# A change to a kernel

A Trainium2 kernel in raw Bass. Each change is traced through the code before it is run; then its result is given, and at the end why.

## The inputs

From the reference program:

~~~python
D_MODEL = 1024
BATCH = 1
SEQ = 1024
DEPTH = 2
HEAD_DIM = 64
ATTN_HEADS = 8
ATTN_KV_HEADS = 2
ATTN_GROUP = ATTN_HEADS // ATTN_KV_HEADS
WINDOW = 128
ATTN_BLOCK = 128
ROPE_THETA = 10000.0
RET_HEADS = 4
RET_DK = 64
RET_DV = 64
RET_CHUNK = 128
GLA_HEADS = 4
GLA_DK = 32
GLA_DV = 64
GLA_CHUNK = 64
GLA_GATE_RANK = 16
GLA_GATE_NORMALIZER = 16.0
EPS = 1e-6
ATTN_W = ATTN_HEADS * HEAD_DIM
RET_W = RET_HEADS * RET_DV
GLA_W = GLA_HEADS * GLA_DV
D_MIX = ATTN_W + RET_W + GLA_W
IN_SIZES = (
    ATTN_HEADS * HEAD_DIM, ATTN_KV_HEADS * HEAD_DIM, ATTN_KV_HEADS * HEAD_DIM, ATTN_W,
    RET_HEADS * RET_DK, RET_HEADS * RET_DK, RET_HEADS * RET_DV, RET_W,
    GLA_HEADS * GLA_DK, GLA_HEADS * GLA_DK, GLA_HEADS * GLA_DV, GLA_W,
    GLA_GATE_RANK,
)
D_IN = sum(IN_SIZES)
IN_SPLITS = [int(s) for s in np.cumsum(IN_SIZES)[:-1]]
CTX_LEN = 256
GRID_W = 64
ATTN_WIDTH = D_MODEL // 2
SGU_WIDTH = D_MODEL // 4
FOURIER_WIDTH = D_MODEL // 4
SGU_HEAD_DIM = 64
def setup_inputs(seed=0):
    out = dict(first_inputs(seed))
    for name, value in second_inputs(seed + 1).items():
        if name != "x":
            out[name + "_2"] = value
    return out
def setup_inputs(seed=0):
    import zlib
    import numpy as np
    out = dict(_drawn_inputs(seed))
    spreads = {}
    factors = {'b_mod': 2.882,
     'pre_norm_gain': 3.61,
     'post_norm_gain': 6.476,
     'attn_sinks': 8.0,
     'gla_gate_b': 8.0,
     'gla_norm_gain': 8.0,
     'g_pre_mix_2': 3.226,
     'sink_2': 64.0,
     'b_sgu_2': 39.45,
     'g_sgu_2': 63.909,
     'g_mix_2': 2.868,
     'g_post_mix_2': 2.831,
     'g_pre_ff_2': 2.906,
     'g_post_ff_2': 2.858}
    for name, (base, spread) in spreads.items():
        noise = np.random.default_rng([zlib.crc32(name.encode()), seed]).standard_normal(out[name].shape)
        drawn = base * np.exp(spread * noise) if base else spread * noise
        out[name] = __import__('jax').numpy.asarray(drawn.astype(out[name].dtype))
    for name, factor in factors.items():
        out[name] = (out[name] * factor).astype(out[name].dtype)
    return out
~~~

## The kernel

This version passes the check below. Parts that the changes do not touch are left out, as marked.

~~~python
from contextlib import ExitStack
from functools import partial
import numpy as np
import concourse.bass as bass
from concourse import mybir
F32 = mybir.dt.float32
F32R = mybir.dt.float32r
BF16 = mybir.dt.bfloat16
I32 = mybir.dt.int32
U8 = mybir.dt.uint8
ALU = mybir.AluOpType
ACT = mybir.ActivationFunctionType
AX_X = mybir.AxisListType.X
P = 128
D = 1024
KB = D // P
SEQ = 1024
W = 512
NB = SEQ // W
NT = W // P
DEPTH = 2
UNITS = DEPTH * NB
EPS = 1e-6
GQ, GK, GV, RQ, RV, RK, AK, AQ, AV, GATE1, OUT1, CH1 = 0, 1, 2, 4, 6, 8, 10, 11, 15, 16, 24, 32
ROPED = [4, 5, 8, 9, 10, 11, 12, 13, 14]
ROPE1 = len(ROPED)
GATE_RANK = 16
LEVELS = 7
ATT_SCALE = 64 ** -0.5
HEAD_PAIRS = [0, 4, 1, 5, 2, 6, 3, 7]
LOGIT_AT, DIAG_AT = 4, 6
LEVEL_AT = [8, 9, 10, 11, 12, 14, 16]
FINAL_AT = [18, 19, 20, 21, 22]
RET_AT = [23, 24, 25, 26, 27]
SCORE_AT = [30 + 2 * j for j in range(8)]
TURN_AT = [33 + 2 * j for j in range(8)]
VALUE_AT = [35 + 2 * j for j in range(7)] + [48]
ROPE_AT = [2 * c + 3 for c in ROPED]
V_AT = 34
HEAD_SUM_AT = [30, 31, 38, 39]
HEAD_ORDER = [2, 3, 0, 1]
MIX_ORDER = [6, 4, 5, 7, 0, 1, 2, 3]
CTX = 256
GRID_W = 64
TOKENS = SEQ + CTX
VEC = 3
MOD1, MOD2 = 3 * KB, 6 * KB
MODS = DEPTH * (MOD1 + MOD2)
MOD_FIRST = 2 * KB
MOD_GROUP = 4
MOD_RING = 4
V2, K2, GV2, U2, Q2, F2 = 0, 1, 2, 4, 6, 10
IN2 = 12
FF_GROUPS = 4
FF_CH = 8
FF2 = FF_GROUPS * 2 * FF_CH
CH2 = IN2 + KB + FF2
DFT = 16
A1, B1, G1, A2, B2, G2 = range(0, 48, 8)
C_A, C_B, C_G, C_GB, C_GN, C_ONE, C_SINK = 0, 8, 16, 24, 25, 26, 32
NCOL1 = 40
class Sig:
    def __init__(self, sem, per=0, start=0):
        self.sem, self.per, self.start = sem, per, start
    def after(self, it, n):
        if isinstance(it, int):
            return self.sem, self.start + it * self.per + n
        return self.sem, it * self.per + (self.start + n)
    @property
    def one(self):
        return self.sem, 1
class Chain:
    def __init__(self, eng, sem):
        self.eng, self.sem, self.base, self.n = eng, sem, 0, 0
        self.reg, self.per, self.trips = 0, 0, 1
    def enter(self, reg, trips, per):
        self.base, self.n = self.base + self.n, 0
        self.reg, self.per, self.trips = reg, per, trips
    def leave(self):
        assert self.n == self.per, (self.n, self.per)
        self.base, self.n = self.base + self.per * self.trips, 0
        self.reg, self.per, self.trips = 0, 0, 1
    def link(self, ins):
        self.n += 1
        ins.then_inc(self.sem, 1)
        value = self.base + self.n
        self.eng.wait_ge(self.sem, value if isinstance(self.reg, int) else self.reg * self.per + value)
def constants():
    f = np.float32
    c = {}
    c["ident"] = np.eye(P, dtype=f)
    c["ones"] = np.ones((P, P), f)
    half = np.arange(P) // 64
    c["vector_rows"] = (np.arange(P)[:, None] % 32 == np.arange(VEC)[None, :]).astype(f)
    c["ones64"] = (half[:, None] == half[None, :]).astype(f)
    inv_a = (10000.0 ** (-np.arange(0, 64, 2, dtype=np.float64) / 64)).astype(f)
    steps = np.arange(32, dtype=f) * f(1 / 31)
    steps[-1] = 1
    inv_r = f(1) / np.power(10000.0, steps.astype(np.float64)).astype(f)
    turned = np.where(np.arange(P) % 64 < 32, -1, 1).astype(f)
    c["inv_freq"] = np.stack([np.tile(inv_a, 4) * turned, np.tile(inv_r, 4) * turned], 1)
    i, j = np.arange(P)[:, None], np.arange(2 * P)[None, :]
    rel = i + P - j
    ok = (rel >= 0) & (rel < P)
    c["mask1"] = np.stack([np.where(ok & (j >= P), 0, -1e30), np.where(ok, 0, -1e30)], 1).astype(f)
    log_g = np.log(1.0 - 2.0 ** (-5.0 - np.arange(4)))
    idx = np.arange(P, dtype=np.float64)
    diff = idx[None, :] - idx[:, None]
    dm = np.where(diff >= 0, np.exp(log_g[:, None, None] * np.maximum(diff, 0)), 0) * 64 ** -0.5
    c["ret_mask"] = dm.transpose(1, 0, 2).astype(f)
    qd = np.exp(log_g[:, None] * (idx + 1))
    c["ret_qdecay"] = np.stack([qd[2 * n + half] for n in range(2)], 1).astype(f)
    kd = np.exp(log_g[:, None] * (P - 1 - idx)) * 64 ** -0.5
    c["ret_kdecay"] = np.repeat(kd.T, 64, axis=1).astype(f)
    c["ret_cdecay"] = np.stack([np.exp(log_g * P)[2 * n + half] for n in range(2)], 1).astype(f)
    c["gla_heads"] = (np.arange(P)[:, None] // 32 == np.arange(256)[None, :] // 64).astype(f)
    m = np.zeros((P, LEVELS, P), np.uint8)
    a = np.arange(P)
    for lv in range(LEVELS):
        s = 64 >> lv
        m[:, lv] = (a[:, None] // s % 2 == 0) & (a[None, :] // s == a[:, None] // s + 1)
    c["gla_mask"] = m
    inv = (10000.0 ** (-np.arange(16, dtype=np.float64) / 16)).astype(f)
    tok = np.arange(SEQ)
    row, column = (tok // GRID_W).astype(f), (tok % GRID_W).astype(f)
    ang = np.concatenate([inv[:, None] * row[None], inv[:, None] * column[None]])
    ang = np.tile(ang, (4, 1)).astype(np.float64)
    c["rope2"] = np.stack([np.cos(ang), np.sin(ang) * turned[:, None]], 1).astype(f)
    i, j = np.arange(P)[:, None], np.arange(3 * P)[None, :] - P
    band = np.abs(j - i) <= P
    c["mask2"] = np.stack([np.where(ok, 0, -1e30) for ok in (band & (j >= 0), band, band & (j < P))], 1).astype(f)
    w = 2 * np.pi * np.outer(np.arange(64), np.arange(64)) / 64
    two = np.kron(np.eye(2), np.ones((64, 64)))
    c["dft_dims"] = (np.concatenate([np.tile(np.cos(w), (2, 2)) * two, np.tile(np.sin(w), (2, 2)) * two], 1) / 256).astype(f)
    w = 2 * np.pi * (np.outer(np.arange(SEQ), np.arange(SEQ)) % SEQ) / SEQ
    c["dft_tokens"] = np.stack([chunked(v.astype(f)).reshape(-1, 2, P, SEQ) for v in (np.cos(w), -np.sin(w))], 1)\
        .reshape(-1, P, SEQ)
    w = 2 * np.pi * (np.outer(np.arange(CTX), np.arange(CTX)) % CTX) / CTX
    both = np.stack([2 * np.cos(w), -2 * np.sin(w)])
    c["dft_ctx"] = both.reshape(2, 2, P, CTX).transpose(2, 0, 1, 3).astype(f)
    return c
TWO_PI = 2 * np.pi
C1 = 6.28125
C2 = 0.0019350051879882812
C3 = TWO_PI - C1 - C2
MAGIC = 12582912.0
PI_IN = 3.1415925
def mod_products(nc, bank, at, cact, ring, slot):
    for k in range(KB):
        j = k % 4
        last = nc.tensor.matmul(bank[32 * j:32 * j + 32, at:at + P], cact[:, k, :], ring[:, slot, k * P:(k + 1) * P],
                                start=(k < 4), stop=(k >= 4))
    return last
def load_and_modulate(nc, t, a, sem):
    groups = MOD_FIRST // MOD_GROUP
    with ExitStack() as ctx:
        def sb(name, shape, dt=F32):
            return ctx.enter_context(nc.sbuf_tensor(name, shape, dt))
        ring = sb("first_ring", [P, MOD_FIRST, D])
        pos_f, ang, turns, arg = sb("pos_f", [P, SEQ]), sb("ang", [P, SEQ]), sb("turns", [P, SEQ]), sb("arg", [P, 4, SEQ])
        pos_i = arg[:, 3, :].bitcast(I32)
        cvec, inv, sinks = sb("cvec", [P, KB, VEC]), sb("inv", [P, 2]), sb("sinks", [P, DEPTH, 8])
        mask_f, ga_raw = sb("mask_f", [P, 2, 2 * P]), sb("ga_raw", [P, DEPTH, P])
        row = sb("first_row", [P, 2, MOD_GROUP * P])
        psR = [ctx.enter_context(nc.psum_tensor(f"psR{n}", [P, 512], F32)) for n in range(2)]
        psM = ctx.enter_context(nc.psum_tensor("psM", [P, 512], F32))
        vec_in, pos_in, bias_in, small_in = sem("vec_in"), sem("pos_in"), sem("bias_in"), sem("small_in")
        chunk_in = [sem(f"mod_chunk_in{n}") for n in range(groups)]
        cact_ready, args_ready, sines = sem("cact_ready"), sem("args_ready"), sem("sines")
        summed, row_ready, turned = sem("first_summed"), sem("first_row_ready"), sem("mod_turned_first")
        ga_high = sem("ga_high")
        block = ctx.enter_context(nc.Block())
        @block.sync
        def _(sp):
            sp.dma_start(cvec[:], a["c"]).then_inc(vec_in, 16)
            sp.dma_start(t["vector_rows"][:], a["vector_rows"]).then_inc(vec_in, 16)
            for m in range(MOD_GROUP):
                sp.dma_start(ring[:, m, :], a["w_mod"][m]).then_inc(chunk_in[0], 16)
            sp.dma_start(pos_i, a["positions"]).then_inc(pos_in, 16)
            sp.dma_start(inv[:], a["inv_freq"]).then_inc(pos_in, 16)
            for m in range(MOD_GROUP, MOD_FIRST):
                sp.dma_start(ring[:, m, :], a["w_mod"][m]).then_inc(chunk_in[m // MOD_GROUP], 16)
            for m in range(MOD_RING):
                sp.dma_start(t["mod_ring"][:, m, :], a["w_mod"][MOD_FIRST + m]).then_inc(t["mod_in"][m], 16)
            for n in range(4):
                sp.wait_ge(sines, n + 1)
                for b in range(NB):
                    sp.dma_start(t["rope_tables"][b, :, n, :], arg[:, n, b * W:(b + 1) * W]).then_inc(t["rope_saved"], 16)
            sp.wait_ge(t["rope_saved"], 16 * 4 * NB)
        @block.scalar
        def _(act):
            act.dma_start(t["x"][:, :, 0:W], a["x"][:, :, 0:W]).then_inc(t["x_in"], 16)
            for dst, name in ((t["mod_bias"], "b_mod"), (t["gains1"], "gains1")):
                act.dma_start(dst[:], a[name]).then_inc(bias_in, 16)
            for dst, name in ((sinks, "sinks1"), (mask_f, "mask1"), (ga_raw, "w1_gate")):
                act.dma_start(dst[:], a[name]).then_inc(small_in, 16)
            for name in CONSTS1:
                act.dma_start(t[name][:], a[name]).then_inc(t["const_in"], 16)
            act.dma_start(t["x"][:, :, W:], a["x"][:, :, W:]).then_inc(t["x_in"], 16)
            act.wait_ge(vec_in, 32)
            act.wait_ge(cact_ready, 1)
            nc.scalar.activation(t["cact"][:, :, 0:VEC], cvec[:], ACT.Silu).then_inc(cact_ready, 1)
            for g in range(groups):
                act.wait_ge(summed, MOD_GROUP * (g + 1))
                if g >= 2:
                    act.wait_ge(turned, g - 1)
                nc.scalar.activation(row[:, g % 2, :], psR[g % 2][:], ACT.Copy).then_inc(row_ready, 1)
            act.wait_ge(small_in, 16 * 3)
            nc.scalar.activation(t["ga_hi"][:], ga_raw[:], ACT.Copy).then_inc(ga_high, 1)
            for n in range(4):
                act.wait_ge(args_ready, n + 1)
                nc.scalar.activation(arg[:, n, :], arg[:, n, :], ACT.Sin).then_inc(sines, 1)
            act.wait_ge(t["const_in"], 16 * len(CONSTS1))
            act.wait_ge(t["x_in"], 32)
        @block.tensor
        def _(pe):
            def to_columns(g):
                pe.wait_ge(row_ready, g + 1)
                for c in range(MOD_GROUP):
                    at = VEC * (g * MOD_GROUP + c)
                    last = nc.tensor.matmul(psM[:, at:at + VEC], row[:, g % 2, c * P:(c + 1) * P], t["vector_rows"][:],
                                            start=True, stop=True)
# ... lines 223 to 272 left out
    at, cols = l * MOD1, t["cols1"]
# ... lines 274 to 277 left out
    at, cols = l * MOD1, t["cols1"]
# ... lines 279 to 281 left out
    at = DEPTH * MOD1 + l * MOD2
# ... lines 283 to 289 left out
def first_block(nc, t, a, sem):
    with ExitStack() as ctx:
        def sb(name, shape, dt=F32):
            return ctx.enter_context(nc.sbuf_tensor(name, shape, dt))
# ... lines 294 to 322 left out
        lin0, lin1 = (ctx.enter_context(nc.psum_tensor(f"lin{n}", [P, 512], F32)) for n in range(2))
        quad = ctx.enter_context(nc.psum_tensor("quad", [P, 2048], F32))
        bankE = ctx.enter_context(nc.psum_tensor("bankE", [P, 512], F32))
        bankM = ctx.enter_context(nc.psum_tensor("bankM", [P, 512], F32))
# ... lines 327 to 329 left out
        def mixed(j):
            return rq[:, j, :] if j < 2 else gv[:, :, (j - 2) * P:(j - 1) * P]
        def like(v, j):
            return v if j < 2 else v.rearrange("p (t k) -> p t k", k=P)
        def sig(name, per, start=0):
            return Sig(sem(name), per, start)
# ... lines 336 to 368 left out
        def a_col(no, k):
            return cols1[:, no // NB, C_A + k:C_A + k + 1] if no < UNITS else t["cols2"][:, 0, 0, A1 + k:A1 + k + 1]
        def b_col(no, k):
            return cols1[:, no // NB, C_B + k:C_B + k + 1] if no < UNITS else t["cols2"][:, 0, 0, B1 + k:B1 + k + 1]
        def group_of(it, s):
            return it * mod_groups + s // 4
        def mod_source(m):
            return a["w_mod"][m] if m < DEPTH * MOD1 else a["w_ada"][m - DEPTH * MOD1]
# ... lines 377 to 410 left out
        def _(pool):
# ... lines 412 to 452 left out
            def mixers(it, at):
                if at == DIAG_AT:
                    pool.wait_ge(*bsum_ready.after(it, 1))
                    distance(it, 0)
                    distance(it, 1)
                if at == DIAG_AT + 1:
                    keys(it, 0)
                if at in LEVEL_AT:
                    lv = LEVEL_AT.index(at)
                    if lv + 1 < LEVELS:
                        keys(it, lv + 1)
                    if lv + 2 <= LEVELS:
                        distance(it, lv + 2)
                    if lv == LEVELS - 1:
                        pool.wait_ge(*eb_ready.after(it, 1))
                        nc.gpsimd.tensor_tensor(qe, gq[:], eb, ALU.mult).then_inc(*qe_ready.one)
                        pool.wait_ge(*e_ready.after(it, LEVELS + 1))
                        nc.gpsimd.tensor_tensor(khat, gk[:], zed[:, LEVELS % 2], ALU.mult).then_inc(*kh_ready.one)
                if at in RET_AT[:NT]:
                    n = RET_AT.index(at)
                    if n == 0:
                        decayed_queries(it, 0)
                        decayed_queries(it, 1)
                    elif n + 1 < NT:
                        decayed_queries(it, n + 1)
                if at - 1 in SCORE_AT:
                    normalized(it, SCORE_AT.index(at - 1))
# ... lines 480 to 492 left out
        def _(act):
# ... lines 494 to 538 left out
            def gla_final(it, n):
                if n < NT:
                    act.wait_ge(*kh_done.after(it, n + 1))
                    if n >= 2:
                        act.wait_ge(*g_out.after(it, n - 1))
                    nc.scalar.activation(khT[:, n % 2, :], bankE[:, 0:P], ACT.Copy).then_inc(*kh_evac.one)
                if n:
                    m = n - 1
                    act.wait_ge(*g_out.after(it, n))
                    nc.scalar.activation(gv[:, m, :], four[2 * (m % 2) + 1][:, 0:256], ACT.Copy).then_inc(*g_evac.one)
# ... lines 549 to 569 left out
            def mixers(it, at):
                if at == LOGIT_AT - 1:
                    act.wait_ge(*ga_done.after(it, 1))
                    nc.scalar.activation(ga[:], bankE[0:GATE_RANK, :], ACT.Copy).then_inc(*ga_ready.one)
                if at == LOGIT_AT:
                    log_decay(it)
                if at == DIAG_AT + 1:
                    decay(it, 0)
                    decay(it, 1)
                if at in LEVEL_AT:
                    lv = LEVEL_AT.index(at)
                    if lv + 2 <= LEVELS:
                        decay(it, lv + 2)
                    if lv == 2:
                        nc.scalar.activation(eb, bsum[:], ACT.Exp).then_inc(*eb_ready.one)
                        nc.scalar.activation(elast[:], bsum[:, P - 1::P], ACT.Exp).then_inc(*eb_ready.one)
                if at in FINAL_AT:
                    gla_final(it, FINAL_AT.index(at))
                if at == FINAL_AT[-1] + 2:
                    act.wait_ge(*g_evac.after(it, NT))
                    head_squares(it, 0)
                if at in RET_AT[1:]:
                    m = RET_AT.index(at) - 1
                    act.wait_ge(*r_out.after(it, m + 1))
                    nc.scalar.activation(rq[:, :, m * P:(m + 1) * P], bankE[:, 0:256].rearrange("p (c n) -> p c n", n=P),
                                         ACT.Copy).then_inc(*r_evac.one)
                if at == RET_AT[-1] + 2:
                    act.wait_ge(*r_evac.after(it, NT))
                    act.wait_ge(*kh_done.after(it, NT))
                    head_squares(it, 2)
                if at in SCORE_AT:
                    exponentials(it, SCORE_AT.index(at))
                if at in HEAD_SUM_AT:
                    head_root(it, HEAD_SUM_AT.index(at))
                if at == V_AT:
                    act.wait_ge(*v_turned.after(it, 1))
                    act.wait_ge(*carried.after(it, 1))
                    nc.scalar.activation(av[:, 1:, :].rearrange("p t n -> p (t n)"), bankE[:], ACT.Copy).then_inc(*v_ready.one)
                if at in TURN_AT:
                    transposed(it, TURN_AT.index(at))
# ... lines 610 to 707 left out
        def _(dve):
# ... lines 709 to 778 left out
            def retention(it, n):
                if n < NT:
                    dve.wait_ge(*r_scores.after(it, n + 1))
                    if n >= 2:
                        dve.wait_ge(*r_out.after(it, n - 1))
                    else:
                        dve.wait_ge(*g_out.after(it, NT))
                    by_parity = scm[:, n % 2].rearrange("p (c a) i -> p a c i", a=2)
                    nc.vector.tensor_tensor(by_parity, quad[:, 0:1024].rearrange("p (a c i) -> p a c i", a=2, i=P)[:, :, 0:2, :],
                                            t["ret_mask"][:].rearrange("p (c a) i -> p a c i", a=2), ALU.mult)
                    nc.vector.tensor_tensor(kd[:, n % 2], four[2][:, 0:256], t["ret_kdecay"][:], ALU.mult).then_inc(*r_kd.one)
                if n:
                    dve.wait_ge(*r_out.after(it, n))
                    link(nc.vector.tensor_tensor(rnew[:], four[3][:, 0:256].rearrange("p (c v) -> p c v", c=2),
                                                 ones64[:].rearrange("p (o v) -> p o v", o=1).to_broadcast([P, 2, P]), ALU.mult))
                    for c in range(2):
                        last = nc.vector.scalar_tensor_tensor(rstate[:, c, :], rstate[:, c, :], t["ret_cdecay"][:, c:c + 1],
                                                              rnew[:, c, :], ALU.mult, ALU.add)
                    last.then_inc(*r_state.one)
                    dve.wait_ge(*r_state.after(it, n))
# ... lines 799 to 879 left out
            def mixers(it, at):
                if at == ROPE_AT[-1]:
                    rotate(it, ROPE1 - 1)
                if at == LOGIT_AT + 1:
                    log_sums(it)
                if at == DIAG_AT:
                    diagonal(it)
                if at == DIAG_AT + 1:
                    queries(it, 0)
                if at in LEVEL_AT:
                    lv = LEVEL_AT.index(at)
                    if lv + 1 < LEVELS:
                        queries(it, lv + 1)
                    pick(it, lv)
                if at in FINAL_AT[1:]:
                    gla_state(it, FINAL_AT.index(at) - 1)
                if at in RET_AT:
                    retention(it, RET_AT.index(at))
                if at in HEAD_SUM_AT[1::2]:
                    n = HEAD_SUM_AT.index(at)
                    head_scale(it, n - 1)
                    head_scale(it, n)
                if at in SCORE_AT:
                    maximum(it, SCORE_AT.index(at))
                if at - 1 in SCORE_AT:
                    denominator(it, SCORE_AT.index(at - 1))
                if at in TURN_AT:
                    transposed(it, TURN_AT.index(at))
                if at in VALUE_AT[1::2]:
                    attended(it, VALUE_AT.index(at) // 2)
                if at in ROPE_AT[:-1]:
                    rotate(it, ROPE_AT.index(at))
# ... lines 912 to 955 left out
        def _(pe):
            def high_products(it, c, ks=range(KB), when=None):
                if ks[0] == 0 or c in (OUT1, OUT1 + 1):
                    pe.wait_ge(*lin_free.after(it, c + 1))
                    pe.wait_ge(*w_hi.after(it, c + 1))
                for k in ks:
                    if when:
                        pe.wait_ge(*when(k))
                    for h in (h_hi, h_lo):
                        last = nc.tensor.matmul(bank[c % 2], whi[:, c % 2, k * P:(k + 1) * P], h[:, k, :],
                                                start=(k == 0 and h is h_hi), stop=False)
                last.then_inc(*hi_used.one)
            def low_products(it, c):
                pe.wait_ge(*w_split.after(it, c + 1))
                for k in range(KB):
                    last = nc.tensor.matmul(bank[c % 2], wlo[:, c % 2, k * P:(k + 1) * P], h_hi[:, k, :],
                                            start=False, stop=(k == KB - 1))
                last.then_inc(*lin_done.one)
            def token_half(it, c, half):
                if half == 0:
                    pe.wait_ge(*lin_free.after(it, c + 2))
                    pe.wait_ge(*w_hi.after(it, c + 2))
                for n, (h, w) in enumerate(((h_hi, whi), (h_lo, whi), (h_hi, wlo))):
                    if n == 2 and half == 0:
                        pe.wait_ge(*w_split.after(it, c + 2))
                    for tile in (half, half + 2):
                        for k in range(KB):
                            at = tile % 2 * 256
                            last = nc.tensor.matmul(bank[tile // 2][:, at:at + 256].rearrange("p (c n) -> p c n", n=P),
                                                    h[:, k, tile * P:(tile + 1) * P], w[:, 0:2, k * P:(k + 1) * P],
                                                    start=(k == n == 0), stop=(k == KB - 1 and n == 2))
                    if half and n:
                        last.then_inc((hi_used if n == 1 else lin_done).sem, 2)
# ... lines 989 to 1005 left out
                        if k == KB - 1 and n:
                            last.then_inc(*(hi_used if n == 1 else lin_done).one)
                    if k < KB - 1:
                        last.then_inc(*h_used.one)
            def gate_rank(it):
                l = it // NB
                for k in range(KB):
                    at = slice(k * GATE_RANK, (k + 1) * GATE_RANK)
                    for n, (w, h) in enumerate(((t["ga_hi"], h_hi), (t["ga_hi"], h_lo), (t["ga_lo"], h_hi))):
                        last = nc.tensor.matmul(bankE[0:GATE_RANK, :], w[:, l, at], h[:, k, :],
                                                start=(k == 0 and n == 0), stop=(k == KB - 1 and n == 2))
                last.then_inc(*ga_done.one)
            def x_summed(no):
                pe.wait_ge(*x_add.after(no, KB - 1))
                nc.tensor.matmul(four[0], ones[:], x_total, start=True, stop=True).then_inc(*x_sum.one)
            def y_summed(it):
                pe.wait_ge(*y_add.after(it, KB - 1))
                nc.tensor.matmul(four[1], ones[:], y_total, start=True, stop=True).then_inc(*y_sum.one)
            def level(it, lv):
                pe.wait_ge(*lk_ready.after(it, lv + 1))
                pe.wait_ge(*lq_ready.after(it, lv + 1))
                pe.wait_ge(*g_picked.after(it, lv + 1))
                for n in range(NT):
                    for h in range(4):
                        rows = slice(32 * h, 32 * h + 32)
                        last = nc.tensor.matmul(four[h][:, n * P:n * P + 64], lk[rows, lv % 2, n * P:(n + 1) * P],
                                                lq[rows, lv % 2, n * 64:(n + 1) * 64], start=True, stop=True)
                last.then_inc(*g_scored.one)
            def diagonal(it):
                pe.wait_ge(*sig_ready.after(it, 1))
                if it:
                    pe.wait_ge(*y_rstd.after(it - 1, 1))
                for n in range(NT):
                    part = slice(n * P, (n + 1) * P)
                    for h in range(4):
                        rows = slice(32 * h, 32 * h + 32)
                        last = nc.tensor.matmul(four[h][:, part], gk[rows, part], gq[rows, part], start=True, stop=True)
                last.then_inc(*g_scored.one)
            def gla_final(it, n):
                if n < NT:
                    if n == 0:
                        pe.wait_ge(*kh_ready.after(it, 1))
                        pe.wait_ge(*ga_ready.after(it, 1))
                    else:
                        pe.wait_ge(*kh_evac.after(it, n))
                    nc.tensor.transpose(bankE[:, 0:P], khat[:, n * P:(n + 1) * P], ident[:]).then_inc(*kh_done.one)
                if n:
                    m = n - 1
                    pe.wait_ge(*kh_evac.after(it, m + 1))
                    if m == 0:
                        pe.wait_ge(*qe_ready.after(it, 1))
                        pe.wait_ge(*g_picked.after(it, LEVELS + 1))
                    else:
                        pe.wait_ge(*g_state.after(it, m))
                    if m >= 2:
                        pe.wait_ge(*g_evac.after(it, m - 1))
                    out = four[2 * (m % 2) + 1]
                    nc.tensor.matmul(four[2 * (m % 2)][:, 0:256], khT[:, m % 2, :], gv[:, m, :], start=True, stop=True)
                    for c in range(2):
                        both = slice(c * P, (c + 1) * P)
                        nc.tensor.matmul(out[:, both], gstate[:, both], qe[:, m * P:(m + 1) * P],
                                         start=True, stop=False, skip_group_check=True)
                        for h in (2 * c, 2 * c + 1):
                            half = slice(64 * (h % 2), 64 * (h % 2) + 64)
                            last = nc.tensor.matmul(out[half, both], gv[:, m, 64 * h:64 * h + 64], gsc[:, NT * h + m, :],
                                                    start=False, stop=(h % 2 == 1), skip_group_check=True)
                    last.then_inc(*g_out.one)
            def retention(it, n):
                if n < NT:
                    part = slice(n * P, (n + 1) * P)
                    if n:
                        pe.wait_ge(*r_kd.after(it, n))
                    else:
                        pe.wait_ge(*rope_done.after(it, 4))
                        pe.wait_ge(*g_state.after(it, NT))
                        pe.wait_ge(*g_evac.after(it, NT))
                    for c in range(2):
                        for a_ in range(2):
                            half = slice(64 * a_, 64 * a_ + 64)
                            nc.tensor.matmul(four[a_][:, c * P:(c + 1) * P], rk[half, c, part], rq[half, c, part],
                                             start=True, stop=True)
                    for c in range(2):
                        last = nc.tensor.transpose(four[2][:, c * P:(c + 1) * P], rk[:, c, part], ident[:])
                    last.then_inc(*r_scores.one)
                if n:
                    m = n - 1
                    pe.wait_ge(*r_kd.after(it, m + 1))
                    pe.wait_ge(*r_qd.after(it, m + 1))
                    if m:
                        pe.wait_ge(*r_state.after(it, m))
                        pe.wait_ge(*r_evac.after(it, m))
                    else:
                        pe.wait_ge(*kh_evac.after(it, NT))
                    for c in range(2):
                        both = slice(c * P, (c + 1) * P)
                        nc.tensor.matmul(four[3][:, both], kd[:, m % 2, both], rv[:, m, both], start=True, stop=True)
                    for c in range(2):
                        both = slice(c * P, (c + 1) * P)
                        nc.tensor.matmul(bankE[:, both], rstate[:, c, :], qd[:, m % 2, c, :],
                                         start=True, stop=False, skip_group_check=True)
                        for h in (2 * c, 2 * c + 1):
                            half = slice(64 * (h % 2), 64 * (h % 2) + 64)
                            last = nc.tensor.matmul(bankE[half, both], rv[:, m, 64 * h:64 * h + 64], scm[:, m % 2, h, :],
                                                    start=False, stop=(h % 2 == 1), skip_group_check=True)
                    last.then_inc(*r_out.one)
            def head_sum(it, n):
                pe.wait_ge(*head_sq_ready.after(it, n + 1))
                if n in (0, 2):
                    pe.wait_ge(*mod_out.after(it * mod_groups + HEAD_SUM_AT[n] // 8, 1))
                else:
                    pe.wait_ge(*head_log.after(it, n))
                nc.tensor.matmul(bankM[:], ones64[:], head_sq[HEAD_ORDER[n]], start=True, stop=True).then_inc(*head_summed.one)
            def score(it, j):
                n, pair = j // 2, j % 2
                if j == 0:
                    pe.wait_ge(*r_kd.after(it, NT))
                    pe.wait_ge(*rope_done.after(it, 7))
                elif j == 1:
                    pe.wait_ge(*rope_done.after(it, ROPE1))
                if j:
                    pe.wait_ge(*exp_done.after(it, j))
                for i in range(2):
                    for kv in range(2):
                        half = slice(64 * kv, 64 * kv + 64)
                        last = nc.tensor.matmul(four[kv][:, i * 256:i * 256 + 256], aq[half, 2 * pair + i, n * P:(n + 1) * P],
                                                ak[half, n * P:n * P + 2 * P], start=True, stop=True)
                last.then_inc(*s_ready.one)
            def turn_probs(it, j):
                pe.wait_ge(*pn_ready.after(it, j + 1))
                if j:
                    pe.wait_ge(*pt_evac_a.after(it, j))
                    pe.wait_ge(*pt_evac_d.after(it, j))
                else:
                    pe.wait_ge(*r_state.after(it, NT))
                for kb in range(2):
                    for g in range(4):
                        last = nc.tensor.transpose(four[2 + kb][:, g * P:(g + 1) * P], probs[j % 2][:, g, kb * P:(kb + 1) * P],
                                                   ident[:])
                last.then_inc(*pt_done.one)
            def values(it, j):
                n, pair = j // 2, j % 2
                pe.wait_ge(*pt_evac_a.after(it, j + 1))
                pe.wait_ge(*pt_evac_d.after(it, j + 1))
                if j == 0:
                    pe.wait_ge(*v_ready.after(it, 1))
                if n and pair == 0:
                    pe.wait_ge(*ao_done.after(it, n))
                for kb in range(2):
                    for kv in range(2):
                        half = slice(64 * kv, 64 * kv + 64)
                        last = nc.tensor.matmul(bankE[half, 256 * pair:256 * pair + 256], av[:, n + kb, half],
                                                probsT[j % 2][:, kb, 256 * kv:256 * kv + 256], start=(kb == 0), stop=(kb == 1))
                last.then_inc(*pv_done.one)
            def turn_values(it):
                pe.wait_ge(*v_raw.after(it, 1))
                pe.wait_ge(*r_evac.after(it, NT))
                for n in range(NT):
                    last = nc.tensor.transpose(bankE[:, n * P:(n + 1) * P], turn[:, 1, n * P:(n + 1) * P], ident[:])
                last.then_inc(*v_turned.one)
            def mod_step(it, s):
                g = group_of(it, s)
                if s % 4 < 2:
                    if s % 4 == 0 and g:
                        pe.wait_ge(*mod_out.after(g - 1, 1))
                        for n in (1, 3):
                            if s == HEAD_SUM_AT[n] // 2 + 1:
                                pe.wait_ge(*head_log.after(it, n + 1))
                    for c in (2 * (s % 4), 2 * (s % 4) + 1):
                        pe.wait_ge(mod_in[c], 16 * (g + 1))
                        mod_products(nc, bankM, c * P, cact, mod_ring, c).then_inc(*mod_summed.one)
                elif s % 4 == 2:
                    pe.wait_ge(*mod_row_ready.after(g, 1))
                    for c in range(MOD_GROUP):
                        last = nc.tensor.matmul(bankM[:, VEC * c:VEC * c + VEC], mod_row[:, c * P:(c + 1) * P], t["vector_rows"][:],
                                                start=True, stop=True)
                    last.then_inc(*mod_turned.one)
            def mixers(it, at):
                if at == 2:
                    gate_rank(it)
                if at == LOGIT_AT:
                    pe.wait_ge(*ga_ready.after(it, 1))
                    nc.tensor.matmul(four[0], t["gate_w"][:, it // NB, :], ga[:], start=True, stop=True).then_inc(*logit_done.one)
                if at == DIAG_AT:
                    diagonal(it)
                if at in LEVEL_AT:
                    level(it, LEVEL_AT.index(at))
                if at in FINAL_AT:
                    gla_final(it, FINAL_AT.index(at))
                if at in RET_AT:
                    retention(it, RET_AT.index(at))
                if at in HEAD_SUM_AT:
                    head_sum(it, HEAD_SUM_AT.index(at))
                if at == V_AT:
                    turn_values(it)
                if at in SCORE_AT:
                    score(it, SCORE_AT.index(at))
                if at in TURN_AT:
                    turn_probs(it, TURN_AT.index(at))
                if at in VALUE_AT:
                    values(it, VALUE_AT.index(at))
            x_summed(0)
            for it in range(UNITS):
                for s in range(OUT1):
                    mod_step(it, s)
                    mixers(it, 2 * s)
                    if s in (GV, RV):
                        token_half(it, s, 0)
                    elif s in (GV + 1, RV + 1):
                        token_half(it, s - 1, 1)
                    else:
                        high_products(it, s, when=(lambda k: h_ready.after(it, k + 1)) if s == 0 else None)
                        if it and s == 0:
                            y_summed(it - 1)
                        mixers(it, 2 * s + 1)
                        low_products(it, s)
                mod_step(it, OUT1)
                mixers(it, 2 * OUT1)
                for c in range(2):
                    pe.wait_ge(*lin_free.after(it, OUT1 + c + 1))
                    pe.wait_ge(*w_split.after(it, OUT1 + c + 1))
                    out_products(it, c, MIX_ORDER[:4])
                mod_step(it, OUT1 + 1)
                for c in range(2):
                    out_products(it, c, MIX_ORDER[4:])
                for k in range(2, KB):
                    mod_step(it, OUT1 + k)
                    if k == 5:
                        x_summed(it + 1)
                    if k < KB - 1:
                        high_products(it, OUT1 + k)
                        low_products(it, OUT1 + k)
                    else:
                        last_products(it, OUT1 + k)
            y_summed(UNITS - 1)
class Rows:
    def __init__(self, l, b):
        self.l, self.b, self.context = l, b, b == NB
        self.w = CTX if self.context else W
        self.tiles = self.w // P
        self.latent_it = NB * l + b
        self.v = 1 if self.context else 0
        self.cols = slice(SEQ, TOKENS) if self.context else slice(b * W, b * W + W)
        self.in_no = (NB + 1) * l + IN_ROWS[l].index(b)
        self.gate_no = self.in_no - l if not (l and self.context) else None
        self.ff_no = (NB + 1) * l + FF_ROWS[l].index(b) if b in FF_ROWS[l] else None
        self.in_at = S1_AT[l] + sum(2 if (l and r == NB) else IN2 for r in IN_ROWS[l][:IN_ROWS[l].index(b)])
RAW2 = 4
class Norm:
    def __init__(self, rows, no, gain=None, shift=None, after=None):
        self.rows, self.no, self.gain, self.shift = rows, no, gain, shift
        self.after = after
IN_ROWS, MERGE_ROWS, FF_ROWS = [[0, NB, 1], [NB, 0, 1]], [[0, 1, NB], [0, 1]], [[0, NB, 1], [0, 1]]
S1_AT, DFT_AT, WO_AT, FF_AT = [], [], [], []
_at = 0
for _l in range(DEPTH):
    _n = NB + 1 if _l == 0 else NB
    S1_AT.append(_at)
    _at += NB * IN2 + (IN2 if _l == 0 else 2)
    DFT_AT.append(_at)
    _at += DFT
    WO_AT.append(_at)
    _at += _n * KB
    FF_AT.append(_at)
    _at += _n * FF2
CHUNKS2 = _at
LATENT_STEPS = SEQ // P * 4
STEPS2 = [LATENT_STEPS + CTX // P * 4, LATENT_STEPS]
STEP_AT = [0, STEPS2[0]]
DIM_POINT, DFT_POINT = IN2, IN2 + 2
MERGE_POINT = DFT_POINT + DFT
MIX_SQUARES = [4, 5, 6, 7, 0, 1, 2, 3]
MIX_OF = [0, 0, 0, 0, 1, 1, 2, 2]
def second_block(nc, t, a, sems, out):
    sem = sems
    with ExitStack() as ctx:
        def sb(name, shape, dt=F32):
            return ctx.enter_context(nc.sbuf_tensor(name, shape, dt))
        x, whi, wlo, cols2 = t["x"], t["whi"], t["wlo"], t["cols2"]
        late_raw = sb("late_raw", [P, 2, D])
        raw_chunk = [(t["wraw"], late_raw)[n // 2][:, n % 2, 0:D] for n in range(RAW2)]
        xc = sb("xc", [P, KB, CTX])
        h_hi, h_lo = t["h_hi"], t["h_lo"]
        y, tmp, rstd = sb("y", [P, KB, W]), sb("tmp2", [P, 8, W]), sb("rstd2", [P, W])
        staged = sb("staged", [P, KB, W])
        ALL_KEYS = CTX + SEQ + 2 * P
        KEYS = 3 * P + CTX
        keys = sb("keys", [P, ALL_KEYS])
        vx, vc = sb("vx", [P, SEQ // P + 2, P]), sb("vc", [P, CTX // P, P])
        nmax, sink_arg, esum, esink, rden = (sb(n, [P, 2, 2]) for n in ("nmax2", "sink_arg2", "esum2", "esink2", "rden2"))
        maxima = sb("mx2", [P, 2, 4])
        mx, far = maxima[:, :, 0:2], maxima[:, :, 2:4]
        ms = sb("ms", [P, 16])
        mask, dims = sb("mask_band", [P, 3, 3 * P], BF16), sb("dims", [P, 256])
        w_s, b_s = sb("w_s", [P, DEPTH, 4, P]), sb("b_s", [P, DEPTH, 2, P])
        g_s, g_m, neg_sink = sb("g_s", [P, DEPTH, 2]), sb("g_m", [P, DEPTH, KB]), sb("neg_sink", [P, DEPTH, 8])
        with ExitStack() as mixers:
            q, u, f = (mixers.enter_context(nc.sbuf_tensor(n, [P, c, TOKENS], F32))
                       for n, c in (("q", 4), ("u", 2), ("f", 2)))
        a_hi, a_lo = sb("a_hi", [P, FF_CH, W], F32R), sb("a_lo", [P, FF_CH, W], F32R)
        table, gvn = y[:, 0:2, :], y[:, 2:4, :].rearrange("p a (n c) -> p (a n) c", c=256)
        dft_ctx = y[:, 4:6, :].rearrange("p a (k n) -> p a k n", k=2)
        staged_flat = staged[:].rearrange("p a n -> p (a n)")
        probs = [staged_flat[:, 2 * KEYS * n:2 * KEYS * (n + 1)].rearrange("p (v k) -> p v k", v=2) for n in range(2)]
        probsT = staged_flat[:, 4 * KEYS:6 * KEYS].rearrange("p (v k) -> p v k", v=2)
        mask_f = tmp[:, 0:3, 0:3 * P]
        lin = ctx.enter_context(nc.psum_tensor("lin2", [P, 1024], F32))
        scores = ctx.enter_context(nc.psum_tensor("scores2", [P, 3 * 512], F32))
        bankT = ctx.enter_context(nc.psum_tensor("bankT2", [P, 1024], F32))
        bankO = ctx.enter_context(nc.psum_tensor("bankO2", [P, 512], F32))
        bank = [lin[:, 512 * n:512 * n + 512] for n in range(2)]
        turnT = [bankT[:, 512 * n:512 * n + 512] for n in range(2)]
        def residual(p, k):
            return xc[:, k, :] if p.context else x[:, k, p.cols]
        def mixed(p, j):
            return (q[:, j, p.cols] if j < 4 else u[:, j - 4, p.cols] if j < 6 else f[:, j - 6, p.cols])
        def column(p, at):
            return cols2[:, p.l, p.v, at:at + 1]
        before = DEPTH * NB * CH1
        chunk_in = [Sig(t["raw_in"][n].sem if n < 2 else sem(f"c_late_in{n}"), 16 // RAW2,
                        (before // 2 * 16 if n < 2 else 0) + 16 - 16 // RAW2 * n) for n in range(RAW2)]
        w_hi, w_split = (Sig(t[n].sem, 1, before) for n in ("w_hi", "w_split"))
        lin_done, lin_free, hi_used = (Sig(t[n].sem, 1, before) for n in ("lin_done", "lin_free", "hi_used"))
        EVACUATED = 3
        def sig(name, per, start=0):
            return Sig(sem("c_" + name), per, start)
        consts_in, consts_ready, table_in = sig("consts_in", 0), sig("consts_ready", 0), sig("table_in", 16)
        norms = {n: {s: sig(f"{n}_{s}", per) for s, per in
                     (("sq", KB), ("add", KB - sums), ("sum", sums), ("rstd", sums), ("scaled", KB), ("hi", KB), ("ready", KB))}
                 for n, sums in (("pre", 1), ("mix", 3), ("post", 1))}
        mix_log = sig("mix_log", 3)
        updated = sig("updated", KB)
        rope_raw, rope_done = sig("rope_raw", 5), sig("rope_done", 5)
        rope_turned = [sig(f"rope_turned{n}", 0) for n in range(2)]
        gv_in, gv_ms, gv_rs, gv_ready = sig("gv_in", 4), sig("gv_ms", 1), sig("gv_rs", 1), sig("gv_ready", 1)
        v_turned, v_ready = sig("v_turned", 1), sig("v_ready", 1)
        h_used = sig("h_used", KB - 1)
        sgu_mm, sgu_done = sig("sgu_mm", 1), sig("sgu_done", 1)
        NDIM = [TOKENS // P, SEQ // P]
        dim_mm, dim_hi, dim_ready = sig("dim_mm", TOKENS // P), sig("dim_hi", TOKENS // P), sig("dim_ready", SEQ // P)
        ctx_dft, ctx_dft_done = sig("ctx_dft", 0), sig("ctx_dft_done", 0)
        s_ready, nm_ready, exp_done, pt_done, pt_evac_a, pt_evac_d, pv_done = (Sig(v.sem, 1, 8 * UNITS) for v in t["attention"])
        s_far, pn_ready, ao_done = sig("s_far", 1), sig("pn_ready", 1), sig("ao_done", 1)
        a_sq = sig("a_sq", FF_CH)
        a_hi_ready, a_ready = sig("a_hi_ready", FF_CH), sig("a_ready", FF_CH, 2)
        saved = sig("saved", 0)
        wait_seat = sem("c_wait_seat")
        dve_chain, act_chain = t["dve_chain"], t["act_chain"]
        block = ctx.enter_context(nc.Block())
        def rows_in(l, order):
            return [Rows(l, b) for b in order[l]]
        def pre_mix(l, b):
            p = Rows(l, b)
            return Norm(p, p.in_no - 1 + 3 * l, A1, B1, post_ff(l - 1, b) if l else None)
        def pre_ff(l, b):
            p = Rows(l, b)
            return Norm(p, p.ff_no + 2 + 3 * l, A2, B2, post_mix(l, b))
        def mix(l, b):
            return Norm(Rows(l, b), 3 * l + b)
        def post_mix(l, b):
            return Norm(Rows(l, b), 2 * 3 * l + b, G1)
        def post_ff(l, b):
            p = Rows(l, b)
            return Norm(p, 2 * 3 * l + len(FF_ROWS[l]) + FF_ROWS[l].index(b), G2)
        def sources(n, kind, k):
            p = n.rows
            return mixed(p, k) if kind == "mix" else residual(p, k)
        def scaled_at(n, kind, k):
            p = n.rows
            if kind == "mix":
                return mixed(p, k)
            return tmp[:, 2 + k % 2, 0:p.w] if p.context and p.l else staged[:, k, 0:p.w]
        def slots(*at):
            return [tmp[:, k, :] for k in at]
        S1_SUMS, FF_SUMS, NEXT_SUMS = (slots(0), tmp[:, 1, :]), (slots(6), tmp[:, 7, :]), (slots(4), tmp[:, 5, :])
        LAST_SUMS = [y[:, 6, :]], y[:, 7, :]
        MIX_SUMS, POST_SUMS = (slots(4, 5, 6), tmp[:, 7, :]), (slots(0), tmp[:, 1, :])
        def pre_sums(n):
            p = n.rows
            if n.shift == B2 or (p.l and p.context):
                return FF_SUMS
            return (NEXT_SUMS if p.l else S1_SUMS) if p.b != 1 else LAST_SUMS
        def part_of(kind, k):
            return (MIX_OF[k], k in (0, 4, 6)) if kind == "mix" else (0, k == 0)
        def adds_before(kind, k):
            order = MIX_SQUARES if kind == "mix" else list(range(KB))
            return sum(not part_of(kind, j)[1] for j in order[:order.index(k)])
        def squares_before(kind, k):
            return MIX_SQUARES.index(k) if kind == "mix" else k
        MIX_ADDS = [5, 1, 2]
        def step_of(l, i):
            return (i // 4, i % 4) if i < LATENT_STEPS else (SEQ // P + (i - LATENT_STEPS) // 4, (i - LATENT_STEPS) % 4)
        def blocks_of(tile):
            return (3, 2) if tile < SEQ // P else (1, 1)
        def score_cols(tile, kv):
            if tile < SEQ // P:
                return scores[:, P + KEYS * kv:P + KEYS * (kv + 1)]
            return scores[:, 512 * kv:512 * kv + CTX]
        def local_scores(kv):
            return scores[:, P:4 * P] if kv == 0 else scores[:, 1024:1024 + 3 * P]
        def both_scores(tile):
            if tile < SEQ // P:
                return scores[:, P:P + 2 * KEYS].rearrange("p (v k) -> p v k", v=2)
            return scores[:, 0:1024].rearrange("p (v k) -> p v k", v=2)[:, :, 0:CTX]
        def steps_done(l, i):
            return STEP_AT[l] + min(max(i, 0), STEPS2[l])
        def token_cols(tile):
            return slice(tile * P, (tile + 1) * P)
        def gate_slot(p):
            return 11 if p.b == 1 else 10
        def ropes_of(p):
            return {} if p.context else {K2: 0, **{Q2 + r: 1 + r for r in range(4)}}
# ... lines 1417 to 1424 left out
        def squares_at(first, s):
            return {0: (0, 1), 1: (2, 3), 2: (4, 5), 3: (6, 7)}.get(s - first, ())
# ... lines 1427 to 1445 left out
        def merge_at(l, b):
            return WO_AT[l] + MERGE_ROWS[l].index(b) * KB
        def ff_at(l, b):
            return FF_AT[l] + FF_ROWS[l].index(b) * FF2
        def merge_point(l, b, k):
            return MERGE_POINT + MERGE_ROWS[l].index(b) * KB + k
        def merge_squares(k):
            return {1: MIX_SQUARES[0:2], 2: MIX_SQUARES[2:4], 4: MIX_SQUARES[4:8]}.get(k, ())
# ... lines 1454 to 2162 left out
            def high_products(g, s, p, parts, ks=range(KB), when=None, between=None):
                if ks[0] == 0:
                    pe.wait_ge(*lin_free.after(g, 1))
                    pe.wait_ge(*w_hi.after(g, 1))
                for k in ks:
                    if when:
                        pe.wait_ge(*when(k))
                    if between and k == KB // 2:
                        between()
                    for h in parts:
                        last = nc.tensor.matmul(bank[s][:, 0:p.w], whi[:, s, k * P:(k + 1) * P], h[:, k, 0:p.w],
                                                start=(k == 0 and h is parts[0]), stop=False)
                if ks[-1] == KB - 1:
                    last.then_inc(*hi_used.one)
            def low_products(g, s, p, parts):
                pe.wait_ge(*w_split.after(g, 1))
                for k in range(KB):
                    last = nc.tensor.matmul(bank[s][:, 0:p.w], wlo[:, s, k * P:(k + 1) * P], parts[0][:, k, 0:p.w],
                                            start=False, stop=(k == KB - 1))
                last.then_inc(*lin_done.one)
# ... lines 2183 to 2280 left out
            def token_half(g, p, half, low, between=None):
                if half == 0 and not low:
                    pe.wait_ge(*lin_free.after(g, 2))
                    pe.wait_ge(*w_hi.after(g, 2))
                if half == 0 and low:
                    pe.wait_ge(*w_split.after(g, 2))
                for h, w in (((h_hi, wlo),) if low else ((h_hi, whi), (h_lo, whi))):
                    if between and h is h_lo:
                        between()
                    for tile in range(half, p.tiles, 2):
                        for k in range(KB):
                            at = tile % 2 * 256
                            last = nc.tensor.matmul(bank[tile // 2][:, at:at + 256].rearrange("p (c n) -> p c n", n=P),
                                                    h[:, k, tile * P:(tile + 1) * P], w[:, 0:2, k * P:(k + 1) * P],
                                                    start=(k == 0 and h is h_hi and not low), stop=(k == KB - 1 and low))
                if half:
                    last.then_inc((lin_done if low else hi_used).sem, 2)
            def turn_values(p):
                pe.wait_ge(*lin_free.after(p.in_at + V2, EVACUATED))
                for n in range(p.tiles):
                    tile = slice(n * P, (n + 1) * P)
                    last = nc.tensor.transpose(bankO[:, tile], tmp[:, 7, tile], ident[:])
                last.then_inc(*v_turned.one)
# ... lines 2304 to 2533 left out
def program(nc, a, out):
    with ExitStack() as ctx:
        def sem(name):
            return ctx.enter_context(nc.semaphore(name))
        def sb(name, shape, dt=F32):
            return ctx.enter_context(nc.sbuf_tensor(name, shape, dt))
# ... lines 2540 to 2549 left out
        t["rope_tables"] = nc.dram_tensor("rope_tables", (NB, P, 4, W), F32, kind="Internal").ap()
        with ExitStack() as first:
            def sb1(name, shape, dt=F32):
                return first.enter_context(nc.sbuf_tensor(name, shape, dt))
# ... lines 2554 to 2566 left out
def columns(v):
    return np.moveaxis(v.reshape(*v.shape[:-1], -1, P), -1, 0)
def kernel(**inp):
# ... lines 2570 to 2585 left out
    gn = np.tile(inp["gla_norm_gain"], (1, 2))
# ... lines 2587 to 2613 left out
    aps = {k: nc.dram_tensor(f"in_{k}", v.shape, mybir.dt.from_np(v.dtype), kind="ExternalInput").ap() for k, v in a.items()}
    out = nc.dram_tensor("out", (P, KB, SEQ), F32, kind="ExternalOutput").ap()
# ... lines 2616 to 2620 left out
~~~

## The check

Each version is built for the chip and then run in the instruction-level simulator with its race detector on. The run must end, and the outputs must be finite and agree with the reference within bounds. A version can fail by a data race, a semaphore race, a deadlock, NaN or inf, wrong values, a read of memory that it has not written, or a refusal by the build. The simulator fills memory that was never written with NaN and refuses most reads of bytes that still belong to an earlier tile.

## Change 1, to the kernel above

~~~diff
--- before.py
+++ after.py
@@ -29,7 +29,7 @@
 ATT_SCALE = 64 ** -0.5
 HEAD_PAIRS = [0, 4, 1, 5, 2, 6, 3, 7]
 LOGIT_AT, DIAG_AT = 4, 6
-LEVEL_AT = [8, 9, 10, 11, 12, 14, 16]
+LEVEL_AT = [9, 10, 11, 12, 13, 14, 16]
 FINAL_AT = [18, 19, 20, 21, 22]
 RET_AT = [23, 24, 25, 26, 27]
 SCORE_AT = [30 + 2 * j for j in range(8)]
@@ -1193,7 +1193,7 @@
                     gla_final(it, FINAL_AT.index(at))
                 if at in RET_AT:
                     retention(it, RET_AT.index(at))
-                if at in HEAD_SUM_AT:
+                if at in HEAD_SUM_AT[::2]:
                     head_sum(it, HEAD_SUM_AT.index(at))
                 if at == V_AT:
                     turn_values(it)
@@ -1206,18 +1206,22 @@
             x_summed(0)
             for it in range(UNITS):
                 for s in range(OUT1):
-                    mod_step(it, s)
                     mixers(it, 2 * s)
                     if s in (GV, RV):
                         token_half(it, s, 0)
+                        mod_step(it, s)
                     elif s in (GV + 1, RV + 1):
                         token_half(it, s - 1, 1)
+                        mod_step(it, s)
                     else:
                         high_products(it, s, when=(lambda k: h_ready.after(it, k + 1)) if s == 0 else None)
                         if it and s == 0:
                             y_summed(it - 1)
+                        mod_step(it, s)
                         mixers(it, 2 * s + 1)
                         low_products(it, s)
+                        if 2 * s + 1 in HEAD_SUM_AT:
+                            head_sum(it, HEAD_SUM_AT.index(2 * s + 1))
                 mod_step(it, OUT1)
                 mixers(it, 2 * OUT1)
                 for c in range(2):
~~~

### Trace

1. The hunks in order:
   - `LEVEL_AT` becomes `[9, 10, 11, 12, 13, 14, 16]`. It places `level` on TensorE (`four[h]`, `g_scored`), `keys`/`distance` on GpSimd, `decay` on ScalarE and `queries`/`pick` on VectorE.
   - `if at in HEAD_SUM_AT[::2]` leaves only points 30 and 38 to `head_sum` in TensorE's `mixers` (bankM, `head_summed`).
   - In the TensorE loop, `mod_step(it, s)` moves behind the first products or the `token_half` of each chunk (bankM, `mod_summed`, `mod_turned`).
   - `head_sum` for points 31 and 39 moves behind `low_products(it, s)`.

2. Head sums: are all four still issued, once each? Points 30 and 38 are even and reach `mixers(it, 2 * s)` at s = 15 and 19. Points 31 and 39 equal 2·15+1 and 2·19+1. Neither s is in (2, 3, 6, 7), so the `else` branch issues them. The order stays n = 0, 1, 2, 3.

3. bankM: can modulation products now meet a head sum?
   - At s = 14, s % 4 == 2, the turning matmuls are issued behind `high_products`. `head_sum(it, 0)` at s = 15 waits `mod_out.after(it * mod_groups + 3, 1)`, since 30 // 8 = 3.
   - `mod_step(it, 15)` has s % 4 == 3 and issues nothing.
   - At s = 16, products of a new group start only after `head_log.after(it, 2)`, by `s == HEAD_SUM_AT[n] // 2 + 1` (31 // 2 + 1 = 16). Head sum 1 was issued at the end of s = 15.
   - At s = 20 the wait is `head_log.after(it, 4)`, and head sum 3 was issued at s = 19.
   
   The guards still stand in front of the bank's next writer.

4. Could the later `head_sum(it, 1)` form a cycle? `low_products(it, 15)` waits `w_split.after(it, 16)`. VectorE's point-31 `head_scale` needs the roots. Whether the split is issued ahead of it lies in left-out engine loops, so this stays open as a possible hang only.

5. Levels: does TensorE reach every point of the new list? It calls `mixers(it, 2 * s)` for every s, but `mixers(it, 2 * s + 1)` only in the `else` branch. The excluded chunks are `s in (GV, RV)` and `s in (GV + 1, RV + 1)`. With GV = 2 and RV = 6 these are 2, 3, 6 and 7, so points 5, 7, 13 and 15 are never visited on this engine.
   - Point 9 is s = 4, odd, `else` branch: level 0 is issued.
   - Points 10, 11 and 12 (s = 5, 5, 6) issue levels 1, 2 and 3.
   - Point 13 needs s = 6 odd. That chunk is RV and runs `token_half(it, 6, 0)` and then `mod_step`. `level(it, 4)` is never issued.
   - Point 14 (s = 7) issues level 5 and point 16 (s = 8) level 6.
   
   The old list used 12, 14 and 16 here, all even.

6. Counts for it = 0, relative to `after`: `diagonal` gives `g_scored` 1 and levels 0 to 3 bring it to 5. At point 14, `level(it, 5)` first executes `pe.wait_ge(*lk_ready.after(it, lv + 1))`, the same for `lq_ready`, then `pe.wait_ge(*g_picked.after(it, lv + 1))`, which is 6. Picking the diagonal and levels 0 to 3 gives 5, in line with `gla_final` asking for `g_picked.after(it, LEVELS + 1)` = 8 over one diagonal and seven levels. The sixth pick must consume a level product that is not in the queue.

7. Could another engine's loop rescue it? The bodies of `pick`, `keys` and `queries`, and the call sites of the other engines, are left out. Two cases cover them.
   - If VectorE visits point 13, `pick(it, 4)` needs the score of level 4, the sixth `g_scored`. TensorE raises `g_scored` again only after `g_picked` reaches 6. Each side holds the other.
   - If VectorE skips 13 as well, `g_picked` stands at 5 when TensorE wants 6. The next pick is of level 5, whose product is behind that very wait.
   
   Even if TensorE passed the wait, only seven `g_scored` increments per unit exist against eight needed, and `gla_final`'s count of 8 stays short. TensorE also carries all later projections, so the program stops in the first unit.

8. Operands: no new operand, shape or buffer appears. The level matmuls keep `four[h][:, n * P:n * P + 64]` in separate banks, and no space is added.

9. Weighing: the missing `level(it, 4)` is met in unit 0 on every schedule and turns into a wait that nothing can satisfy. The reordered modulation steps and head sums close by their waits, apart from the unprinted order in step 4, which comes later than the stop. A race ahead of point 14 has no support in the printed lines. The forecast is a hang at TensorE's point 14, on `g_picked` or on one of the level waits beside it.

Verdict before the run: it deadlocks (chance of passing: 3 in 100).

### Result

The version deadlocked.

~~~text
DeadlockException: Deadlock detected!
simulate(): machine quiescent with 47 timeline(s) still parked — deadlock:
  core 0 I-1163: parked on SemWait { wait: SyncWait { sync_type: semaphore, id: 158, ant_name: Some("g_scored"), wait_mode: sem_ge_imm, wait_value: Some(6), wait_reg: None }, receive_overhead_ns: 35 }
  core 0 I-2015: parked on SemWait { wait: SyncWait { sync_type: semaphore, id: 160, ant_name: Some("z_ready"), wait_mode: sem_ge_imm, wait_value: Some(8), wait_reg: None }, receive_overhead_ns: 8 }
  core 0 I-3917: parked on SemWait { wait: SyncWait { sync_type: semaphore, id: 158, ant_name: Some("g_scored"), wait_mode: sem_ge_imm, wait_value: Some(6), wait_reg: None }, receive_overhead_ns: 7 }
  core 0 I-448: parked on SemWait { wait: SyncWait { sync_type: semaphore, id: 106, ant_name: Some("w_split"), wait_mode: sem_ge_imm, wait_value: Some(9), wait_reg: None }, receive_overhead_ns: 0 }
[cut]
~~~

## Trying a fix

Step 5 found this fault. The wait of I-1163 and I-3917 for `g_scored` 6 is for `level(it, 4)`, which point 13 never issues. The message is cut. Every level needs a point that TensorE visits; 14, 16 and 17 supply that without touching the loop.

~~~diff
--- before.py
+++ after.py
@@ -30,5 +30,5 @@
 HEAD_PAIRS = [0, 4, 1, 5, 2, 6, 3, 7]
 LOGIT_AT, DIAG_AT = 4, 6
-LEVEL_AT = [9, 10, 11, 12, 13, 14, 16]
+LEVEL_AT = [9, 10, 11, 12, 14, 16, 17]
 FINAL_AT = [18, 19, 20, 21, 22]
 RET_AT = [23, 24, 25, 26, 27]
~~~

TensorE visits 9, 10, 11, 12, 14, 16 and 17, so `g_scored` reaches eight per unit before `gla_final` at 18. Point 17 follows `high_products` of the chunk after RV, as the original point 9 follows those after GV. The new risks are an engine's left-out loop ordering around 17, and a hang or race from the moved `mod_step` and `head_sum` that the first stop hid. No space is added, so a pass is likelier than not. Chance of passing: 77 in 100.

The patched version passed the check.

The run confirms that with 14, 16 and 17 every level is issued and the program ends; the patched version was not run on a chip. The patch cures the fault. It keeps the start at point 9 and both TensorE hunks, and gives up the run of consecutive points up to 14: level 4 moves to 14, level 5 to 16 and level 6 to 17. The lists printed above leave no other TensorE entry on a skipped point.

## Why change 1 failed

The deciding rule comes from the code: an entry of a schedule table that TensorE's `mixers` acts on must lie on a point that TensorE's loop visits, which is every even point and, of the odd ones, only those of the `else` branch. Before the change the list had only even points from 12 on, which protected these lines. The Trainium skill's "Debugging Trainium Hangs" names an unsatisfiable semaphore wait as a cause of hangs, so a chip would hang too (not run).

The trace in hindsight. Step 5 decided it, and step 6's count holds. Step 7 rested on left-out bodies and call sites and therefore kept two cases; the parked waits for `g_scored` likely point to the first, in which another engine does reach level 4. Step 4's doubt about the later head sums is settled for the simulator, since the patched version keeps that order and ran to the end. Step 3's bankM reasoning agrees with that run.

To carry over. When a schedule table read by several engine loops is changed, check each new point against every loop's branches, since one engine may skip points that the others visit.
